# A change to a kernel

A Trainium2 kernel in Tile. Each change is traced through the code before it is run; then its result is given, and at the end why.

## The inputs

From the reference program:

~~~python
D_MODEL = 1024
BATCH = 1
SEQ = 256
DEPTH = 2
N_EVEN = (DEPTH + 1) // 2
N_ODD = DEPTH // 2
HEAD_DIM = 64
CONV_W = 3
A_W = D_MODEL // 2
B_W = D_MODEL - A_W
POOL_WINDOWS = (2, 4, 8, 16)
N_POOL = len(POOL_WINDOWS)
POOL_G = B_W // N_POOL
EV_IN_W = 3 * A_W + B_W
MIX_W = A_W + B_W
H_FOX = D_MODEL // (2 * HEAD_DIM)
H_MOBA = D_MODEL // (2 * HEAD_DIM)
H_ATT = H_FOX + H_MOBA
ATT_W = H_ATT * HEAD_DIM
OD_IN_W = 3 * ATT_W + H_FOX
ATTN_SCALE = HEAD_DIM ** -0.5
FOX_Q_BLOCK = 128
MOBA_BLOCK = 256
MOBA_TOPK = 3
MOBA_Q_CHUNK = 32
T5_BUCKETS = 32
T5_MAX_DIST = 128
FORGET_BIAS_INIT = 2.0
D_FF = 2816
RMS_EPS = 1e-6
kernel_name = "hybrid_conv_pool_fox_moba_trunk"
_drawn_inputs = setup_inputs
def setup_inputs(seed: int = 0) -> dict:
    key = jax.random.key(seed)
    ks = jax.random.split(key, 17)
    f32 = jnp.float32
    def nrm(k, shape, scale):
        return jax.random.normal(k, shape, f32) * scale
    out_scale = (2 * DEPTH) ** -0.5
    return {
        "x": nrm(ks[0], (BATCH, SEQ, D_MODEL), 1.0),
        "mix_norm_g": 1.0 + nrm(ks[1], (DEPTH, D_MODEL), 0.05),
        "ffn_norm_g": 1.0 + nrm(ks[2], (DEPTH, D_MODEL), 0.05),
        "final_norm_g": 1.0 + nrm(ks[3], (D_MODEL,), 0.05),
        "ev_w_in": nrm(ks[4], (N_EVEN, D_MODEL, EV_IN_W), D_MODEL ** -0.5),
        "ev_conv_w": nrm(ks[5], (N_EVEN, CONV_W, A_W), CONV_W ** -0.5),
        "ev_pool_w": nrm(ks[6], (N_EVEN, N_POOL, POOL_G, POOL_G), POOL_G ** -0.5),
        "ev_pool_scale": 1.0 + nrm(ks[7], (N_EVEN, B_W), 0.1),
        "ev_w_out": nrm(ks[8], (N_EVEN, MIX_W, D_MODEL), MIX_W ** -0.5 * out_scale),
        "od_w_in": nrm(ks[9], (N_ODD, D_MODEL, OD_IN_W), D_MODEL ** -0.5),
        "od_b_f": FORGET_BIAS_INIT + nrm(ks[10], (N_ODD, H_FOX), 0.5),
        "od_w_out": nrm(ks[11], (N_ODD, ATT_W, D_MODEL), ATT_W ** -0.5 * out_scale),
        "rel_bias": nrm(ks[12], (T5_BUCKETS, H_MOBA), 0.5),
        "ffn_w_in": nrm(ks[13], (DEPTH, D_MODEL, 2 * D_FF), D_MODEL ** -0.5),
        "ffn_conv_w": nrm(ks[14], (DEPTH, CONV_W, D_FF), CONV_W ** -0.5),
        "ffn_conv_b": nrm(ks[15], (DEPTH, D_FF), 0.02),
        "ffn_w_out": nrm(ks[16], (DEPTH, D_FF, D_MODEL), D_FF ** -0.5 * out_scale),
    }
def setup_inputs(seed=0):
    import zlib
    import numpy as np
    out = dict(_drawn_inputs(seed))
    spreads = {}
    factors = {'od_b_f': 20.175, 'ffn_conv_b': 7.556}
    for name, (base, spread) in spreads.items():
        noise = np.random.default_rng([zlib.crc32(name.encode()), seed]).standard_normal(out[name].shape)
        drawn = base * np.exp(spread * noise) if base else spread * noise
        out[name] = jnp.asarray(drawn.astype(out[name].dtype))
    for name, factor in factors.items():
        out[name] = (out[name] * factor).astype(out[name].dtype)
    return out
~~~

## The kernel

This version passes the check below.

~~~python
import math
from contextlib import ExitStack
import numpy as np
import concourse.bass as bass
import concourse.tile as tile
from concourse import mybir
from concourse.masks import make_identity
from concourse._compat import with_exitstack
F32 = mybir.dt.float32
F32R = mybir.dt.float32r
AF = mybir.ActivationFunctionType
ALU = mybir.AluOpType
PSUM = bass.MemoryType.PSUM
DRAM = bass.MemoryType.DRAM
P = 128
T = 256
D = 1024
NK = D // P
DFF = 2816
NF = DFF // P
NG = 4
GROUPS = (0, 2, 3, 1)
WINDOWS = (2, 4, 8, 16)
PAD = 16
NH = 8
NPAIR = 8
HD = 64
EPS = 1e-6
BIG = 1e30
LAG = 4
PRIO = 200
ORDERED = {mybir.EngineType.PE}
WARM = 4
BLK = 1024
STAGED = 8
SPLIT = 7
LOOK = 6
TAIL = 3
LEAD = 8
FIRST = LEAD + T + 512
V_MIX, V_FFN, V_FIN, V_EC, V_PS, V_FC, V_FB = 0, 16, 32, 40, 52, 56, 188
V_N = 232
@with_exitstack
def trunk(ctx, tc, a, out):
    nc = tc.nc
    pool = lambda name, bufs, **k: ctx.enter_context(tc.tile_pool(name=name, bufs=bufs, **k))
    ctx.enter_context(tc.manual_schedule(engines=ORDERED))
    const = pool("const", 1)
    stg = pool("stg", STAGED)
    wgt = pool("wgt", SPLIT)
    hgp = pool("hgp", 1)
    nrm = pool("nrm", 2)
    drp = pool("drp", 1, space=DRAM)
    psA = pool("psA", 4, space=PSUM)
    psB = pool("psB", 4, space=PSUM)
    order = [4, 5, 6, 7, 0, 1, 2, 3]
    ffn_steps = []
    for f in range(NF):
        ffn_steps.append(("in", f))
        if f >= LAG:
            ffn_steps.append(("out", f - LAG))
    last_steps = ffn_steps + [("out", f) for f in range(NF - LAG, NF - TAIL)]
    ffn_steps += [("out", f) for f in range(NF - LAG, NF - 2)]
    blocks = []
    def block(key, src):
        blocks.append((key, src))
    def even_in_blocks(j, kinds="xy"):
        for kind in kinds:
            for q in range(2):
                block(("e" + kind, j, q), a["ev_in"][GROUPS[j], "xy".index(kind), :, q * BLK:(q + 1) * BLK])
    def even_out_block(j):
        block(("eo", j), a["ev_out"][GROUPS[j % NG] + j // NG * NG])
    even_in_blocks(1)
    even_in_blocks(2)
    even_out_block(0)
    even_in_blocks(3, "x")
    even_out_block(NG)
    even_in_blocks(3, "y")
    for j in range(1, NG):
        even_out_block(j)
        even_out_block(j + NG)
    def ffn_blocks(l):
        steps, n = ((ffn_steps, 2), (last_steps, TAIL))[l]
        for kind, f in steps:
            if kind == "in":
                block(("fu", l, f), a["ff_in"][l, f, :, :BLK])
                block(("fg", l, f), a["ff_in"][l, f, :, BLK:])
            else:
                block(("fo", l, f), a["ff_out"][l, f])
        for f in range(NF - n, NF):
            block(("fo", l, f), a["ff_out"][l, f])
    ffn_blocks(0)
    def value_blocks(n):
        for q in range(4):
            block(("v", n, q), a["od_v"][n, :, q * BLK:(q + 1) * BLK])
    def query_key_blocks(p):
        block(("q", p), a["od_qk"][p, :, :BLK])
        block(("k", p), a["od_qk"][p, :, BLK:])
    value_blocks(0)
    query_key_blocks(order[0])
    value_blocks(1)
    for p in order[1:]:
        query_key_blocks(p)
    for p in order:
        block(("oo", p), a["od_out"][p])
    ffn_blocks(1)
    done = {}
    state = {"next": 0, "used": -1}
    def block_tiles(i):
        return (stg.tile([P, BLK], F32, tag="st", name=f"st{i}"),
                wgt.tile([P, BLK], F32R, tag="hi", name=f"hi{i}"),
                wgt.tile([P, BLK], F32R, tag="lo", name=f"lo{i}"))
    def cut(st, hi, lo, s, e):
        nc.scalar.copy(hi[:, s:e], st[:, s:e])
        nc.vector.tensor_sub(lo[:, s:e], st[:, s:e], hi.bitcast(F32)[:, s:e])
    def emit_block(i):
        key, src = blocks[i]
        st, hi, lo = block_tiles(i)
        piece = 512 if i < 2 else BLK
        for s in range(0, BLK, piece):
            nc.sync.dma_start(st[:, s:s + piece], src[:, s:s + piece])
            cut(st, hi, lo, s, s + piece)
        done[key] = (hi, lo)
    def small_block(pool_, src, name):
        cols = src.shape[-1]
        st = pool_.tile([P, cols], F32, name=name + "s")
        hi = pool_.tile([P, cols], F32R, name=name + "h")
        lo = pool_.tile([P, cols], F32R, name=name + "l")
        nc.sync.dma_start(st, src)
        cut(st, hi, lo, 0, cols)
        return hi, lo
    def ahead(n=LOOK):
        while state["next"] < min(state["used"] + 1 + n, len(blocks)):
            emit_block(state["next"])
            state["next"] += 1
    def weights(key):
        state["used"] = max(state["used"], place[key])
        ahead(0)
        return done.pop(key)
    place = {b[0]: i for i, b in enumerate(blocks)}
    dummy = const.tile([P, T], F32, name="dummy")
    nc.vector.memset(dummy, 0.0)
    pw_ = psA.tile([P, 512], F32, tag="ps", name="pwarm")
    for _ in range(WARM):
        nc.tensor.matmul(pw_[:, :T], dummy[:, :P], dummy, start=True, stop=True)
    vec = const.tile([P, V_N], F32, name="vec")
    ident = const.tile([P, P], F32, name="ident")
    make_identity(nc, ident)
    ones = const.tile([P, 1], F32, name="ones")
    nc.vector.memset(ones, 1.0)
    mhalf = const.tile([P, 2], F32, name="mhalf")
    nc.vector.memset(mhalf, -0.5)
    h = const.tile([P, NK, T], F32, name="h")
    def col(i):
        return vec[:, i:i + 1]
    def new_hg():
        t = hgp.tile([P, NK, 2, T], F32R, tag="hg", name="hg")
        return t[:, :, 0, :], t[:, :, 1, :], t
    def scaled_h(hg, b, g0):
        for k in (2 * b, 2 * b + 1):
            scaled_chunk(hg, k, g0)
    def scaled_chunk(hg, k, g0):
        g = col(g0 + k)
        nc.scalar.activation(hg[0][:, k, :], h[:, k, :], AF.Copy, scale=g)
        nc.vector.scalar_tensor_tensor(hg[1][:, k, :], h[:, k, :], g, hg[0].bitcast(F32)[:, k, :],
                                       op0=ALU.mult, op1=ALU.subtract)
    hg = new_hg()
    warm = const.tile([P, 1], F32, name="warm")
    nc.scalar.activation(warm, ones, AF.Square)
    class Stats:
        def __init__(self):
            self.sum = None
        def feed(self, b, h=h):
            sq = nrm.tile([P, 2, T], F32, tag="sq", name="sq")
            nc.scalar.activation(sq, h[:, 2 * b:2 * b + 2, :], AF.Square)
            if self.sum is None:
                self.sum = sq
            else:
                s = nrm.tile([P, 2, T], F32, tag="sqs", name="sqs")
                nc.gpsimd.tensor_add(s, self.sum, sq)
                self.sum = s
        def columns(self, ps):
            tot = nrm.tile([P, T], F32, tag="tot", name="tot", bufs=1)
            nc.gpsimd.tensor_add(tot, self.sum[:, 0, :], self.sum[:, 1, :])
            self.p = ps.tile([P, 512], F32, tag="ps", name="pst")
            for i in range(2):
                nc.tensor.matmul(self.p[:, i:i + 1], tot[:, i * P:(i + 1) * P], ones, start=True, stop=True)
            self.rcol = rstd(self.p)
            return self.rcol
        def rows(self):
            for i in range(2):
                nc.tensor.transpose(self.p[:, 256 + i * P:256 + (i + 1) * P],
                                    self.rcol[:, i:i + 1].to_broadcast([P, P]), ident)
            rrow = nrm.tile([P, T], F32, tag="rrow", name="rrow")
            nc.scalar.copy(rrow, self.p[:, 256:512])
            return rrow
    def rstd(p):
        var = nrm.tile([P, 2], F32, tag="var", name="var")
        nc.vector.tensor_scalar(var, p[:, 0:2], 1.0 / D, EPS, op0=ALU.mult, op1=ALU.add)
        rcol = nrm.tile([P, 2], F32, tag="rcol", name="rcol")
        nc.gpsimd.tensor_tensor(rcol, var, mhalf, op=ALU.pow)
        return rcol
    fs = ExitStack()
    fst = fs.enter_context(tc.tile_pool(name="fst", bufs=1))
    first = fst.tile([P, NK, FIRST], F32, name="first")
    w0h, w0l = ([wgt.tile([P, 2, 512], F32R, tag=t, name=f"{t}{m}_0") for m in range(4)] for t in ("hi", "lo"))
    x0 = first[:, :, LEAD:LEAD + T]
    w0 = first[:, :, LEAD + T:]
    resid = {"t": x0}
    rc = const.tile([P, PAD], F32, name="rc")
    for k in range(NK):
        for s, e in ((0, LEAD + T), (LEAD + T, FIRST)) if k == 0 else ((0, FIRST),):
            nc.sync.dma_start(first[:, k, s:e], a["first"][k, :, s:e])
    st = Stats()
    with tc.manual_schedule(engines={mybir.EngineType.Activation, mybir.EngineType.DVE}):
        for k in range(NK):
            g = first[:, k, 0:1]
            nc.scalar.activation(hg[0][:, k, :], x0[:, k, :], AF.Copy, scale=g)
            wh, wl = (t[k // 2][:, k % 2, :] for t in (w0h, w0l))
            if k == 0:
                nc.vector.tensor_copy(wh, w0[:, k, :])
            else:
                nc.scalar.copy(wh, w0[:, k, :])
            nc.vector.scalar_tensor_tensor(hg[1][:, k, :], x0[:, k, :], g, hg[0].bitcast(F32)[:, k, :],
                                           op0=ALU.mult, op1=ALU.subtract)
            nc.vector.tensor_sub(wl, w0[:, k, :], w0h[k // 2].bitcast(F32)[:, k % 2, :])
        for b in range(4):
            st.feed(b, x0)
    ahead(6)
    nc.sync.dma_start(vec, a["vec"])
    nc.sync.dma_start(rc, a["rcnt"])
    def mm3(o, wh, wl, xh, xl, start, stop, skip=False):
        nc.tensor.matmul(o, wh, xh, start=start, stop=False, skip_group_check=skip)
        nc.tensor.matmul(o, wh, xl, start=False, stop=False, skip_group_check=skip)
        nc.tensor.matmul(o, wl, xh, start=False, stop=stop, skip_group_check=skip)
    def in_chunk(o, w, hg, between=None):
        for k in range(NK):
            if k == NK // 2 and between is not None:
                between()
            s = k * P
            mm3(o, w[0][:, s:s + P], w[1][:, s:s + P], hg[0][:, k, :], hg[1][:, k, :], k == 0, k == NK - 1)
    def in_pair(z, at, hg, between=None):
        for k in range(NK):
            if k == NK // 2 and between is not None:
                between()
            for c in range(2):
                wh, wl = at(k, c)
                mm3(z[:, c, :], wh, wl, hg[0][:, k, :], hg[1][:, k, :], k == 0 and c == 0, k == NK - 1, skip=True)
    def in_halves(z, w, k, x, first=False, last=False):
        wh, wl = (t[:, k * P:(k + 1) * P] for t in w)
        nc.tensor.matmul(z, wh, x[:, k], start=first, stop=False, skip_group_check=True)
        nc.tensor.matmul(z[:, 1, :], wl, x[:, k, 0, :], start=False, stop=last, skip_group_check=True)
    def split(pool_, src, scale, name, bufs=None, between=None):
        kw = {} if bufs is None else {"bufs": bufs}
        hi = pool_.tile([P, T], F32R, tag=name + "h", name=name + "h", **kw)
        lo = pool_.tile([P, T], F32R, tag=name + "l", name=name + "l", **kw)
        if scale is None:
            nc.scalar.copy(hi, src)
        else:
            nc.scalar.activation(hi, src, AF.Copy, scale=scale)
        if between is not None:
            between()
        if scale is None:
            nc.vector.tensor_sub(lo, src, hi.bitcast(F32))
        else:
            nc.vector.scalar_tensor_tensor(lo, src, scale, hi.bitcast(F32), op0=ALU.mult, op1=ALU.subtract)
        return hi, lo
    class Acc:
        def __init__(self, ps):
            self.t = [ps.tile([P, 2, T], F32, tag="ps", name=f"acc{b}") for b in range(4)]
            self.first = [True] * NK
        def add(self, dc, w, y, last):
            o = self.t[dc // 2][:, dc % 2, :]
            s = dc * P
            mm3(o, w[0][:, s:s + P], w[1][:, s:s + P], y[0], y[1],
                self.first[dc] and dc % 2 == 0, last, skip=True)
            self.first[dc] = False
        def add_all(self, w, y):
            for dc in range(NK):
                self.add(dc, w, y, False)
    class TokenAcc:
        def __init__(self, ps):
            self.t = [[ps.tile([P, 512], F32, tag="ps", name=f"ta{i}{n}") for n in range(2)] for i in range(2)]
            for k in range(NK):
                for i in range(2):
                    nc.tensor.matmul(self.t[i][k // 4][:, (k % 4) * P:(k % 4 + 1) * P], h[:, k, i * P:(i + 1) * P],
                                     ident, is_transpose=True, start=k % 4 == 0, stop=False, skip_group_check=True)
        def add(self, i, n, w, y, last):
            s = slice(n * 512, (n + 1) * 512)
            yh, yl = (x[:, i * P:(i + 1) * P] for x in y)
            mm3(self.t[i][n], yh, yl, w[0][:, s], w[1][:, s], False, last, skip=True)
        def add_all(self, w, y):
            for i in range(2):
                for n in range(2):
                    self.add(i, n, w, y, False)
    def close(acc, tail, b, between=None):
        for dc in (2 * b, 2 * b + 1):
            if dc % 2 and between is not None:
                between()
            for i, (w, y) in enumerate(tail):
                acc.add(dc, w, y, i == len(tail) - 1)
        c = slice(2 * b, 2 * b + 2)
        nc.vector.tensor_add(h[:, c, :], acc.t[b], resid["t"][:, c, :])
    def boundary(acc, tail, g0):
        st = Stats()
        hg = new_hg()
        with tc.high_priority(offset=PRIO):
            for b in range(4):
                close(acc, tail, b)
                scaled_h(hg, b, g0)
        for b in range(4):
            st.feed(b)
        ahead()
        return st, hg
    def conv_a(t, u, w0, bias=None):
        if bias is None:
            nc.scalar.activation(t, u, AF.Copy, scale=col(w0 + 2))
        else:
            nc.scalar.activation(t, u, AF.Identity, scale=col(w0 + 2), bias=bias)
    def conv_b(t, u, w0):
        nc.vector.scalar_tensor_tensor(t[:, 1:], u[:, :T - 1], col(w0 + 1), t[:, 1:], op0=ALU.mult, op1=ALU.add)
        nc.vector.scalar_tensor_tensor(t[:, 2:], u[:, :T - 2], col(w0), t[:, 2:], op0=ALU.mult, op1=ALU.add)
    with tc.tile_pool(name="ev", bufs=2) as ev, tc.tile_pool(name="evc", bufs=1) as evc:
        n_lv = sum(i + 2 for i in range(NG))
        lv = evc.tile([P, n_lv, PAD + T], F32, name="lv")
        nc.gpsimd.memset(lv[:, :, 0:PAD], 0.0)
        ya, yb, pooled = {}, {}, {}
        def pool_sums(j, z):
            j = GROUPS[j]
            at = sum(i + 2 for i in range(j))
            nc.vector.tensor_mul(lv[:, at, PAD:], z, rrow)
            for i in range(j + 1):
                s = 1 << i
                nc.gpsimd.tensor_add(lv[:, at + i + 1, PAD:], lv[:, at + i, PAD:], lv[:, at + i, PAD - s:PAD + T - s])
        def pool_less(j):
            j = GROUPS[j]
            at = sum(i + 2 for i in range(j))
            us, cur = lv[:, at, PAD:], at + j + 1
            w = WINDOWS[j]
            pp = ev.tile([P, T], F32, tag="pp", name="pp")
            nc.vector.scalar_tensor_tensor(pp[:, w - 1:], lv[:, cur, PAD + w - 1:], 1.0 / w, us[:, w - 1:],
                                           op0=ALU.mult, op1=ALU.subtract)
            nc.vector.tensor_mul(pp[:, :w - 1], lv[:, cur, PAD:PAD + w - 1], rc[:, :w - 1])
            nc.vector.tensor_sub(pp[:, :w - 1], pp[:, :w - 1], us[:, :w - 1])
            pooled[GROUPS.index(j)] = split(ev, pp, None, "pp_", bufs=3)
        def pool_map(j):
            zp = psA.tile([P, 2, T], F32, tag="ps", name="zp")
            ph = pooled.pop(j)
            g = GROUPS[j]
            mm3(zp[:, 0, :], pwb[0][:, g * P:(g + 1) * P], pwb[1][:, g * P:(g + 1) * P], ph[0], ph[1], True, True)
            yb[j] = split(ev, zp[:, 0, :], col(V_PS + g), "yb", bufs=4)
        def conv_half(j, zx, zy):
            cv = ev.tile([P, T], F32, tag="cv", name="cv")
            nc.vector.tensor_mul(cv, zx[:, 1, :], rrow2)
            nc.vector.tensor_mul(cv, zy[:, 0, :], cv)
            t = ev.tile([P, T], F32, tag="t", name="t")
            conv_a(t, cv, V_EC + 3 * GROUPS[j])
            gb = ev.tile([P, T], F32, tag="gb", name="gb")
            nc.vector.tensor_mul(gb, zy[:, 1, :], rrow)
            conv_b(t, cv, V_EC + 3 * GROUPS[j])
            y = ev.tile([P, T], F32, tag="y", name="y")
            nc.vector.tensor_mul(y, t, gb)
            ya[j] = split(ev, y, None, "ya", bufs=4)
        def even_add(j):
            acc.add_all(weights(("eo", j)), ya[j] if j < NG else yb[j - NG])
            ahead()
        rows_box = []
        def even_in(kind, j, between=None):
            z = (psB if j == 1 else psA).tile([P, 2, T], F32, tag="ps", name="z" + kind)
            w = [weights(("e" + kind, j, q)) for q in range(2)]
            def at(k, c):
                b = (k % 4) * 256 + c * P
                return w[k // 4][0][:, b:b + P], w[k // 4][1][:, b:b + P]
            in_pair(z, at, hg, between)
            return z
        zx0, zy0 = (psA.tile([P, 2, T], F32, tag="ps", name="z" + kind) for kind in "xy")
        for k in range(NK):
            products = [(w, x, c) for c in range(4) for w, x in ((w0h, 0), (w0h, 1), (w0l, 0))]
            if k == 0:
                products = [(w, x, c) for w, x in ((w0h, 0), (w0h, 1), (w0l, 0)) for c in range(4)]
            for n, (w, x, c) in enumerate(products):
                nc.tensor.matmul((zx0, zy0)[c // 2][:, c % 2, :], w[k // 2][:, k % 2, c * P:(c + 1) * P], hg[x][:, k, :],
                                 start=k == 0 and w is w0h and x == 0 and c % 2 == 0,
                                 stop=k == NK - 1 and w is w0l, skip_group_check=True)
        pwb = small_block(evc, a["ev_pw"], "pw")
        zx = even_in("x", 1)
        st.columns(psB)
        zy = even_in("y", 1, lambda: rows_box.append(st.rows()))
        rrow = rows_box[0]
        rrow2 = evc.tile([P, T], F32, name="rrow2")
        nc.vector.tensor_mul(rrow2, rrow, rrow)
        pool_sums(0, zx0[:, 0, :])
        conv_half(0, zx0, zy0)
        pool_less(0)
        pool_sums(1, zx[:, 0, :])
        ahead()
        conv_half(1, zx, zy)
        pool_less(1)
        ahead()
        zx = even_in("x", 2)
        pool_sums(2, zx[:, 0, :])
        ahead()
        zy = even_in("y", 2)
        conv_half(2, zx, zy)
        pool_less(2)
        pool_map(0)
        acc = Acc(psB)
        ahead()
        even_add(0)
        pool_map(1)
        zx = even_in("x", 3)
        pool_sums(3, zx[:, 0, :])
        ahead()
        even_add(NG)
        pool_map(2)
        zy = even_in("y", 3)
        conv_half(3, zx, zy)
        pool_less(3)
        ahead()
        even_add(1)
        even_add(NG + 1)
        pool_map(3)
        even_add(2)
        even_add(NG + 2)
        tail = [(weights(("eo", NG - 1)), ya[NG - 1]), (weights(("eo", 2 * NG - 1)), yb[NG - 1])]
        st, hg = boundary(acc, tail, V_FFN)
    resid["t"] = h
    fs.close()
    def ffn(l, st, hg, ps_z, ps_acc, kind_acc, end, aside=None):
        with tc.tile_pool(name=f"ff{l}", bufs=2) as fp:
            acc = None
            ready = {}
            rrow = None
            early = []
            def new_z():
                return [ps_z.tile([P, 2, T], F32, tag="ps", name=f"z{c}") for c in "ug"]
            def added(z):
                zs = fp.tile([P, 2, T], F32, tag="zs", name="zs", bufs=3)
                zb = fp.tile([P, 2, T], F32, tag="zb", name="zb")
                for c in range(2):
                    nc.scalar.copy(zb[:, c, :], z[c][:, 1, :])
                    nc.vector.tensor_add(zs[:, c, :], z[c][:, 0, :], zb[:, c, :])
                return zs
            def gate(f, zs):
                nc.vector.tensor_mul(zs, zs, rrow[:, None, :].to_broadcast([P, 2, T]))
                t = fp.tile([P, T], F32, tag="t", name="t")
                conv_a(t, zs[:, 0, :], V_FC + (l * NF + f) * 3, bias=col(V_FB + l * NF + f))
                conv_b(t, zs[:, 0, :], V_FC + (l * NF + f) * 3)
                s = fp.tile([P, T], F32, tag="s", name="s")
                nc.scalar.activation(s, t, AF.Silu)
                y = fp.tile([P, T], F32, tag="y", name="y")
                nc.vector.tensor_mul(y, s, zs[:, 1, :])
                ready[f] = split(fp, y, None, "y_", bufs=LAG + 2)
            steps, n = ((ffn_steps, 2), (last_steps, TAIL))[l]
            for kind, f in steps:
                if kind == "out":
                    if acc is None:
                        acc = kind_acc(ps_acc)
                    acc.add_all(weights(("fo", l, f)), ready.pop(f))
                    ahead()
                    continue
                wu, wg = weights(("fu", l, f)), weights(("fg", l, f))
                z = new_z()
                if f == 0:
                    for k in range(NK):
                        for c in range(2):
                            in_halves(z[c], (wu, wg)[c], k, hg[2], k == 0, k == NK - 1)
                    early = added(z)
                    ahead()
                    continue
                for c in range(2):
                    for k in range(NK):
                        in_halves(z[c], (wu, wg)[c], k, hg[2], k == 0, k == NK - 1)
                    if f == 1 and c == 0:
                        st.columns(ps_acc)
                    if f == 2 and c == 0:
                        rrow = st.rows()
                        for b in range(2):
                            gate(b, (early, zs)[b])
                zs = added(z)
                if f >= 2:
                    gate(f, zs)
                ahead()
                if aside is not None and f == 2:
                    aside(ps_acc)
            tail = [(weights(("fo", l, k)), ready.pop(k)) for k in range(NF - n, NF)]
            return end(acc, tail)
    rowd = drp.tile([NH, 384], F32, name="rowd")
    def t5_rows(ps):
        relb = const.tile([32, NH], F32, name="relb")
        nc.gpsimd.dma_start(relb, a["rel_bias"])
        hot = nrm.tile([P, T], F32, tag="tot", name="hot", bufs=1)
        nc.gpsimd.dma_start(hot[:32, :], a["hot"])
        prow = ps.tile([P, 512], F32, tag="ps", name="prow")
        nc.tensor.matmul(prow[:NH, :T], relb, hot[:32, :], start=True, stop=True)
        row = nrm.tile([P, 2, T], F32, tag="sq", name="row")
        row = row.rearrange("p a b -> p (a b)")[:NH, :384]
        nc.gpsimd.memset(row[:, :P - 1], BIG)
        nc.vector.tensor_copy(row[:, P - 1:383], prow[:NH, :T])
        nc.gpsimd.memset(row[:, 383:], BIG)
        nc.gpsimd.dma_start(rowd, row)
    st, hg = ffn(0, st, hg, psA, psB, Acc, lambda acc, tail: boundary(acc, tail, V_MIX + NK), t5_rows)
    with tc.tile_pool(name="od", bufs=2) as od, tc.tile_pool(name="odc", bufs=1) as odc:
        bf = odc.tile([NH, 1], F32, name="bf")
        nc.gpsimd.dma_start(bf, a["od_b_f"])
        va = [odc.tile([P, D], F32, name=f"va{i}") for i in range(2)]
        def values(n):
            pv = [psA.tile([P, 512], F32, tag="ps", name=f"pv{i}") for i in range(2)]
            for q in range(4):
                w = weights(("v", n, q))
                for kk in range(2):
                    k = q * 2 + kk
                    for i in range(2):
                        xh, xl = (x[:, k, i * P:(i + 1) * P] for x in hg[:2])
                        wh, wl = (x[:, kk * 512:(kk + 1) * 512] for x in w)
                        nc.tensor.matmul(pv[i], xh, wh, start=k == 0, stop=False)
                        nc.tensor.matmul(pv[i], xh, wl, start=False, stop=False)
                        nc.tensor.matmul(pv[i], xl, wh, start=False, stop=k == NK - 1)
                    if n == 0 and k == 6:
                        st.columns(psA)
                ahead()
            for i in range(2):
                nc.scalar.activation(va[i][:, n * 512:(n + 1) * 512], pv[i], AF.Copy, scale=st.rcol[:, i:i + 1])
        values(0)
        wf = small_block(odc, a["od_f"], "wf")
        pf = psA.tile([P, 512], F32, tag="ps", name="pf")
        for k in range(NK):
            mm3(pf[:NH, :T], wf[0][:, k * NH:(k + 1) * NH], wf[1][:, k * NH:(k + 1) * NH],
                hg[0][:, k, :], hg[1][:, k, :], k == 0, k == NK - 1)
        rrow = st.rows()
        rq = odc.tile([P, T], F32, name="rq")
        nc.vector.tensor_scalar(rq, rrow, -(HD ** -0.5), None, op0=ALU.mult)
        xg = odc.tile([NH, T], F32, name="xg")
        nc.vector.tensor_mul(xg, pf[:NH, :T], rrow[:NH, :])
        nc.vector.tensor_scalar(xg, xg, bf, None, op0=ALU.add)
        ab = odc.tile([NH, T], F32, name="ab")
        nc.vector.scalar_tensor_tensor(ab, xg, -1.0, xg, op0=ALU.mult, op1=ALU.max)
        nc.scalar.activation(ab, ab, AF.Exp, scale=-1.0)
        nc.scalar.activation(ab, ab, AF.Ln, bias=1.0)
        fc = odc.tile([NH, 2, P + T], F32, name="fc")
        nc.gpsimd.memset(fc[:, :, :P], 0.0)
        nc.vector.scalar_tensor_tensor(fc[:, 0, P:], xg, 0.0, ab, op0=ALU.min, op1=ALU.subtract)
        cur = 0
        for i in range(8):
            s = 1 << i
            nc.gpsimd.tensor_add(fc[:, 1 - cur, P:], fc[:, cur, P:], fc[:, cur, P - s:P + T - s])
            cur = 1 - cur
        fd = drp.tile([NH, T], F32, name="fd")
        nc.gpsimd.dma_start(fd, fc[:, cur, P:])
        fq = odc.tile([P, 2 * NH], F32, name="fq")
        def f_columns():
            pq = psA.tile([P, 512], F32, tag="ps", name="pq")
            for i in range(2):
                nc.tensor.transpose(pq[:, i * NH:(i + 1) * NH], fc[:, cur, P + i * P:P + (i + 1) * P],
                                    ident[:NH, :NH])
            nc.vector.tensor_copy(fq, pq[:, :2 * NH])
        def pair_bias(p):
            b = od.tile([P, 2, T], F32, tag="bias", name="bias", bufs=3)
            if p < 4:
                s = fd[:, :]
                src = bass.AP(tensor=s.tensor, offset=s.offset + 2 * p * T, ap=[[0, P], [T, 2], [1, T]])
            else:
                s = rowd[:, :]
                src = bass.AP(tensor=s.tensor, offset=s.offset + (2 * p - NH) * 384, ap=[[1, P], [384, 2], [1, T]])
            nc.gpsimd.dma_start(b, src)
            return b
        def fox_bias(hh, fbh):
            nb = od.tile([P, 384], F32, tag="nb", name="nb")
            nc.gpsimd.tensor_scalar(nb[:, :T], fbh, fq[:, NH + hh:NH + hh + 1], None, op0=ALU.subtract)
            nc.gpsimd.tensor_scalar(nb[:, T:], fbh[:, :P], fq[:, hh:hh + 1], None, op0=ALU.subtract)
            nc.gpsimd.affine_select(nb[:, P:].rearrange("p (a b) -> p a b", a=2),
                                    nb[:, P:].rearrange("p (a b) -> p a b", a=2),
                                    pattern=[[0, 2], [-1, P]], compare_op=ALU.is_ge, fill=BIG, base=0,
                                    channel_multiplier=1)
            return nb[:, :T], nb[:, T:]
        def bias_of(p):
            b = pair_bias(p)
            if p < 4:
                return [fox_bias(2 * p + s, b[:, s, :]) for s in range(2)]
            return [(b[:, s, ::-1], b[:, s, P - 1::-1]) for s in range(2)]
        def scores(qs, ks, bias):
            pr2 = []
            sums = []
            ps = [psB.tile([P, 512], F32, tag="ps", name=f"ps_s{s}") for s in range(2)]
            for q, e in ((slice(P, T), slice(0, T)), (slice(0, P), slice(T, T + P))):
                for n, (x, y) in enumerate(((0, 0), (0, 1), (1, 0))):
                    for s in range(2):
                        r = slice(s * HD, (s + 1) * HD)
                        nc.tensor.matmul(ps[s][:, e], qs[x][r, q], ks[y][r, :e.stop - e.start], start=n == 0, stop=n == 2)
            for s in range(2):
                n1, n0 = bias[s]
                lg = od.tile([P, 384], F32, tag="lg", name="lg")
                mx = od.tile([P, 2], F32, tag="mx", name="mx")
                nc.vector.tensor_tensor_reduce(lg[:, :T], ps[s][:, :T], n1, 1.0, 3e38, op0=ALU.add, op1=ALU.min,
                                               accum_out=mx[:, 0:1])
                nc.vector.tensor_tensor_reduce(lg[:, T:], ps[s][:, T:T + P], n0, 1.0, 3e38, op0=ALU.add, op1=ALU.min,
                                               accum_out=mx[:, 1:2])
                sm = od.tile([P, 2], F32, tag="sm", name="sm")
                pr = od.tile([P, 384], F32, tag="pr", name="pr", bufs=4)
                nc.scalar.activation(pr[:, :T], lg[:, :T], AF.Exp, scale=-1.0, bias=mx[:, 0:1], accum_out=sm[:, 0:1])
                nc.scalar.activation(pr[:, T:], lg[:, T:], AF.Exp, scale=-1.0, bias=mx[:, 1:2], accum_out=sm[:, 1:2])
                sums.append(sm)
                pr2.append(pr)
            for sm, pr in zip(sums, pr2):
                rs = od.tile([P, 2], F32, tag="rs", name="rs")
                nc.vector.reciprocal(rs, sm)
                nc.vector.tensor_scalar(pr[:, :T], pr[:, :T], rs[:, 0:1], None, op0=ALU.mult)
                nc.vector.tensor_scalar(pr[:, T:], pr[:, T:], rs[:, 1:2], None, op0=ALU.mult)
            return pr2
        def turn(pr2):
            out2 = []
            for pr in pr2:
                pt = psB.tile([P, 512], F32, tag="ps", name="ps_t")
                nc.tensor.transpose(pt[:, 0:P], pr[:, T:], ident)
                nc.tensor.transpose(pt[:, P:2 * P], pr[:, 0:P], ident)
                nc.tensor.transpose(pt[:, 2 * P:3 * P], pr[:, P:2 * P], ident)
                ptb = od.tile([P, 384], F32, tag="ptb", name="ptb")
                nc.scalar.copy(ptb, pt[:, :384])
                out2.append(ptb)
            return out2
        def mix(p, ptbs):
            po = psB.tile([P, 512], F32, tag="ps", name="po")
            for s, ptb in enumerate(ptbs):
                hh = 2 * p + s
                o = po[s * HD:(s + 1) * HD]
                nc.tensor.matmul(o[:, :T], va[0][:, hh * HD:(hh + 1) * HD], ptb[:, :T], start=True, stop=False)
                nc.tensor.matmul(o[:, P:T], va[1][:, hh * HD:(hh + 1) * HD], ptb[:, T:], start=False, stop=True)
            ready[p] = split(od, po[:, :T], None, "yo", bufs=8)
        ready = {}
        def queries(p, between=None):
            z = psA.tile([P, 512], F32, tag="ps", name="zq")
            in_chunk(z[:, :T], weights(("q", p)), hg, between)
            qf = od.tile([P, T], F32, tag="qf", name="qf")
            nc.vector.tensor_mul(qf, z[:, :T], rq)
            ahead()
            return split(od, qf, None, "qs")
        def keys(p, between=None):
            z = psA.tile([P, 512], F32, tag="ps", name="zk")
            in_chunk(z[:, :T], weights(("k", p)), hg, between)
            kf = od.tile([P, T], F32, tag="kf", name="kf")
            nc.vector.tensor_mul(kf, z[:, :T], rrow)
            ahead()
            return split(od, kf, None, "ks")
        qs, ks, pr, pb, turned = {}, {}, {}, {}, {}
        def score(i):
            pr[i] = scores(qs.pop(i), ks.pop(i), pb.pop(i))
        def turn_at(i):
            if i >= 0:
                turned[i] = turn(pr.pop(i))
        def mix_at(i):
            if i >= 0:
                mix(order[i], turned.pop(i))
        for i, p in enumerate(order):
            pb[i] = bias_of(p)
            qs[i] = queries(p, lambda: turn_at(i - 2))
            if i >= 1:
                score(i - 1)
            ks[i] = keys(p, lambda: mix_at(i - 2))
            if i == 0:
                values(1)
            if i == 2:
                f_columns()
        acc = Acc(psA)
        def odd_add(i):
            acc.add_all(weights(("oo", order[i])), ready[order[i]])
        odd_add(0)
        turn_at(NPAIR - 2)
        score(NPAIR - 1)
        odd_add(1)
        mix_at(NPAIR - 2)
        odd_add(2)
        turn_at(NPAIR - 1)
        odd_add(3)
        mix_at(NPAIR - 1)
        odd_add(4)
        odd_add(5)
        tail = [(weights(("oo", p)), ready[p]) for p in order[-2:]]
        st, hg = boundary(acc, tail, V_FFN + NK)
    def final(acc, tail):
        with tc.tile_pool(name="fin", bufs=1) as fin:
            gb = fin.tile([P, D], F32, name="gb")
            gsrc = a["gfin"]
            nc.gpsimd.dma_start(gb, bass.AP(tensor=gsrc.tensor, offset=gsrc.offset, ap=[[0, P], [1, D]]))
            sums = fin.tile([P, 2, 2], F32, name="sums")
            junk = fin.tile([P, 512], F32, name="junk")
            hg_ = fin.tile([P, 2, 512], F32, name="hg_")
            o = fin.tile([P, 2, D], F32, name="o")
            var = fin.tile([P, 2], F32, name="var")
            rcol = fin.tile([P, 2], F32, name="rcol")
            def products(i, n):
                for m, (w, y) in enumerate(tail):
                    acc.add(i, n, w, y, m == len(tail) - 1)
                nc.scalar.activation(junk, acc.t[i][n], AF.Square, accum_out=sums[:, i, n:n + 1])
                if n == 0:
                    nc.vector.tensor_mul(hg_[:, i, :], acc.t[i][0], gb[:, :512])
                    nc.vector.tensor_scalar(var[:, i:i + 1], sums[:, i, 0:1], 1.0 / D, EPS, op0=ALU.mult, op1=ALU.add)
            def send(i, queue):
                r, v = rcol[:, i:i + 1], var[:, i:i + 1]
                nc.vector.scalar_tensor_tensor(v, sums[:, i, 1:2], 1.0 / D, v, op0=ALU.mult, op1=ALU.add)
                nc.gpsimd.tensor_tensor(r, v, mhalf[:, 0:1], op=ALU.pow)
                nc.vector.scalar_tensor_tensor(o[:, i, 512:], acc.t[i][1], r, gb[:, 512:], op0=ALU.mult, op1=ALU.mult)
                nc.scalar.activation(o[:, i, :512], hg_[:, i, :], AF.Copy, scale=r)
                queue.dma_start(out[i, :, :512], o[:, i, :512])
                nc.sync.dma_start(out[i, :, 512:], o[:, i, 512:])
            products(0, 0)
            products(0, 1)
            products(1, 0)
            send(0, nc.sync)
            products(1, 1)
            send(1, nc.scalar)
    def ordered_final(acc, tail):
        with tc.manual_schedule(engines={mybir.EngineType.Activation, mybir.EngineType.DVE}):
            final(acc, tail)
    ffn(1, st, hg, psB, psA, TokenAcc, ordered_final)
def _t5_bucket():
    dist = np.arange(T)
    exact = 16
    d = np.maximum(dist, 1).astype(np.float32)
    lg = exact + (np.log(d / np.float32(exact)) / np.float32(math.log(128 / exact)) * np.float32(16)).astype(np.int32)
    return np.where(dist < exact, dist, np.minimum(lg, 31))
def _layout(i):
    def chunks(w):
        k, f = w.shape
        return w.reshape(k // P, P, f // P, P).transpose(2, 1, 0, 3).reshape(f // P, P, k)
    def cols(v):
        return v.reshape(-1, P).T
    a = {}
    fcw = i["ffn_conv_w"].reshape(2, 3, NF, P).transpose(3, 0, 2, 1).reshape(P, -1)
    ecw = i["ev_conv_w"][0].reshape(3, NG, P).transpose(2, 1, 0).reshape(P, -1)
    a["vec"] = np.concatenate([cols(i["mix_norm_g"]), cols(i["ffn_norm_g"]), cols(i["final_norm_g"]), ecw,
                               cols(i["ev_pool_scale"][0]), fcw, cols(i["ffn_conv_b"])], axis=1)
    e = chunks(i["ev_w_in"][0])
    e = np.stack([e[12:16], e[4:8], e[8:12], e[0:4]]).reshape(4, NG, P, NK, P)
    f = np.zeros((NK, P, FIRST), np.float32)
    f[:, :, 0] = i["mix_norm_g"][0].reshape(NK, P)
    f[:, :, LEAD:LEAD + T] = i["x"][0].T.reshape(NK, P, T)
    f[:, :, LEAD + T:] = e[:, GROUPS[0]].transpose(2, 1, 0, 3).reshape(NK, P, 4 * P)
    a["first"] = f
    a["ev_in"] = e.reshape(2, 2, NG, P, NK, P).transpose(2, 0, 3, 4, 1, 5).reshape(NG, 2, P, 2 * D)
    a["ev_pw"] = i["ev_pool_w"][0].transpose(1, 0, 2).reshape(P, NG * P)
    a["ev_out"] = i["ev_w_out"][0].reshape(NK, P, D)
    ff = []
    for l in range(2):
        c = chunks(i["ffn_w_in"][l])
        ff.append(np.concatenate([c[:NF], c[NF:]], axis=2))
    a["gfin"] = i["final_norm_g"].reshape(1, D)
    a["ff_in"] = np.stack(ff)
    a["ff_out"] = i["ffn_w_out"].reshape(2, NF, P, D)
    w = i["od_w_in"][0]
    c = chunks(w[:, :2 * D])
    a["od_qk"] = np.concatenate([c[:NK], c[NK:]], axis=2)
    a["od_v"] = w[:, 2 * D:3 * D].reshape(NK, P, 2, 512).transpose(2, 1, 0, 3).reshape(2, P, NK * 512)
    a["od_f"] = w[:, 3 * D:].reshape(NK, P, NH).transpose(1, 0, 2).reshape(P, NK * NH)
    a["od_out"] = i["od_w_out"][0].reshape(NK, P, D)
    a["od_b_f"] = i["od_b_f"].reshape(NH, 1)
    a["rel_bias"] = i["rel_bias"]
    hot = np.zeros((32, T), np.float32)
    hot[_t5_bucket(), np.arange(T)] = -1.0
    a["hot"] = hot
    a["rcnt"] = np.broadcast_to((1.0 / np.arange(1, PAD + 1)).astype(np.float32), (P, PAD))
    return a
def kernel(**inputs):
    import concourse.bacc as _bacc
    from concourse.bass_utils import run_bass_kernel_spmd as _run
    inputs = {k: np.asarray(v) for k, v in inputs.items()}
    nc = _bacc.Bacc("TRN2", target_bir_lowering=False, num_devices=1)
    arrays, aps = {}, {}
    for name, v in _layout(inputs).items():
        v = np.ascontiguousarray(v)
        arrays[f"in_{name}"] = v
        aps[name] = nc.dram_tensor(f"in_{name}", v.shape, mybir.dt.from_np(v.dtype), kind="ExternalInput").ap()
    out = nc.dram_tensor("out", (2, P, D), F32, kind="ExternalOutput").ap()
    with tile.TileContext(nc) as tc:
        trunk(tc, aps, out)
    r = _run(nc, [arrays], core_ids=[0])
    return np.asarray(r.results[0]["out"]).reshape(1, T, D)
~~~

## The check

Each version is built for the chip and then run in the instruction-level simulator with its race detector on. The run must end, and the outputs must be finite and agree with the reference within bounds. A version can fail by a data race, a semaphore race, a deadlock, NaN or inf, wrong values, a read of memory that it has not written, or a refusal by the build. The simulator fills memory that was never written with NaN and refuses most reads of bytes that still belong to an earlier tile. Tile gives a tile its slot at its first write; tiles of one tag take their slots in the order in which the code first writes them, while other ready work may be reordered; a deadlock over slots is found when the kernel is built. The race detector takes semaphore waits and drains, with what follows from them, as order. Queue order serves between TensorE's matmuls and transposes, except in the row-tile case below; on another engine it does not order a compute instruction's write after an earlier compute instruction's read, whatever the distance. It also counts as data races, when nothing orders them, two engines on one PSUM bank and 32-partition quadrant, reads included; two matmuls from different row tiles of one tiling mode into one bank and quadrant; and two Pool instructions in which different Q7 cores both read or both write the same 16 partitions, the cores being counted from each operand's start partition. A wait on an engine's compute instruction covers its earlier compute instructions. Most reads of SBUF or PSUM bytes last written under another tensor's name are refused, padding included.

## Change 1, to the kernel above

~~~diff
--- before.py
+++ after.py
@@ -250,6 +250,34 @@
         wh, wl = (t[:, k * P:(k + 1) * P] for t in w)
         nc.tensor.matmul(z, wh, x[:, k], start=first, stop=False, skip_group_check=True)
         nc.tensor.matmul(z[:, 1, :], wl, x[:, k, 0, :], start=False, stop=last, skip_group_check=True)
+    ROWS = (slice(0, P // 2), slice(P // 2, P))
+    turns = {"last": None, "token": None}
+    def sync(ins, to):
+        tc.add_manual_dep(ins, to.name, mybir.DependencyInfo(mybir.DependencyClass.Sync, mybir.DependencyReason.DATA),
+                          reason="row halves take turns at a bank")
+    def row_mm(half, o, w, x, start, stop):
+        ins = nc.tensor.matmul(o, w[ROWS[half]], x[ROWS[half]], start=start, stop=stop, skip_group_check=True).ins
+        if turns["token"] is not None:
+            sync(ins, turns["token"])
+            turns["token"] = None
+        turns["last"] = ins
+    def turn_ends():
+        token = nc.gpsimd.nop().ins
+        sync(token, turns["last"])
+        return token
+    def in_rows(zs, ws, x, first, last):
+        for k in range(NK):
+            for lo in (0, 1):
+                for half, (z, w) in enumerate(zip(zs, ws)):
+                    wk = w[lo][:, k * P:(k + 1) * P]
+                    if lo:
+                        row_mm(half, z[:, 1, :], wk, x[:, k, 0, :], False, last and k == NK - 1)
+                    else:
+                        row_mm(half, z, wk, x[:, k], first and k == 0, False)
+    def mm3_rows(os, ss, ms, start):
+        for n, (i, j) in enumerate(((0, 0), (0, 1), (1, 0))):
+            for half in range(2):
+                row_mm(half, os[half], ss[half][i], ms[half][j], start[half] and n == 0, False)
     def split(pool_, src, scale, name, bufs=None, between=None):
         kw = {} if bufs is None else {"bufs": bufs}
         hi = pool_.tile([P, T], F32R, tag=name + "h", name=name + "h", **kw)
@@ -278,6 +306,16 @@
         def add_all(self, w, y):
             for dc in range(NK):
                 self.add(dc, w, y, False)
+        def add_rows(self, w, y, units):
+            for u in units:
+                bs = [(u + v) % 4 for v in (0, 2)]
+                for c in range(2):
+                    dcs = [2 * b + c for b in bs]
+                    mm3_rows([self.t[b][:, c, :] for b in bs],
+                             [[x[:, dc * P:(dc + 1) * P] for x in w] for dc in dcs], (y, y),
+                             [self.first[dc] and c == 0 for dc in dcs])
+                    for dc in dcs:
+                        self.first[dc] = False
     class TokenAcc:
         def __init__(self, ps):
             self.t = [[ps.tile([P, 512], F32, tag="ps", name=f"ta{i}{n}") for n in range(2)] for i in range(2)]
@@ -293,6 +331,11 @@
             for i in range(2):
                 for n in range(2):
                     self.add(i, n, w, y, False)
+        def add_rows(self, w, y, units):
+            at = [divmod((u + v) % 4, 2) for u in units for v in (0, 2)]
+            for pair in zip(at[::2], at[1::2]):
+                mm3_rows([self.t[i][n] for i, n in pair], [[x[:, i * P:(i + 1) * P] for x in y] for i, n in pair],
+                         [[x[:, n * 512:(n + 1) * 512] for x in w] for i, n in pair], (False, False))
     def close(acc, tail, b, between=None):
         for dc in (2 * b, 2 * b + 1):
             if dc % 2 and between is not None:
@@ -452,15 +495,32 @@
                 nc.vector.tensor_mul(y, s, zs[:, 1, :])
                 ready[f] = split(fp, y, None, "y_", bufs=LAG + 2)
             steps, n = ((ffn_steps, 2), (last_steps, TAIL))[l]
+            tokens = {}
+            def out_half(n, w, y):
+                turns["token"] = tokens.pop("out", None)
+                acc.add_rows(w, y, range(2 * n, 2 * n + 2))
+                tokens["out"] = turn_ends()
             for kind, f in steps:
                 if kind == "out":
-                    if acc is None:
-                        acc = kind_acc(ps_acc)
-                    acc.add_all(weights(("fo", l, f)), ready.pop(f))
-                    ahead()
+                    if f >= NF - LAG:
+                        acc.add_all(weights(("fo", l, f)), ready.pop(f))
+                        ahead()
                     continue
                 wu, wg = weights(("fu", l, f)), weights(("fg", l, f))
                 z = new_z()
+                if f >= LAG:
+                    if acc is None:
+                        acc = kind_acc(ps_acc)
+                    in_rows(z, (wu, wg), hg[2], True, False)
+                    token = turn_ends()
+                    w, y = weights(("fo", l, f - LAG)), ready.pop(f - LAG)
+                    out_half(0, w, y)
+                    turns["token"] = token
+                    in_rows(z[::-1], (wg, wu), hg[2], False, True)
+                    gate(f, added(z))
+                    out_half(1, w, y)
+                    ahead()
+                    continue
                 if f == 0:
                     for k in range(NK):
                         for c in range(2):
~~~

### Trace

1. The diff, hunk by hunk.
- Hunk 1 adds `ROWS`, `turns`, `sync`, `row_mm`, `turn_ends`, `in_rows`, `mm3_rows`: matmuls on partitions 0-63 or 64-127 of both operands, a GpSimd `nop` as token, manual Sync edges.
- Hunk 2 adds `Acc.add_rows`: banks `acc0..acc3`, pairs `(u, u+2) % 4`.
- Hunk 3 adds `TokenAcc.add_rows`: banks `ta00..ta11`, same pairing.
- Hunk 4 adds `tokens` and `out_half`, skips the "out" steps with f < 18, and gives "in" steps with f ≥ 4 a new path. It touches the z tiles (tag `ps`), tags `hi`/`lo` (7 slots), `y_h`/`y_l` (6 slots), `zs`, `zb`.

2. Operands and the rule they fall under. `w[ROWS[half]]` is [64,128] and `x[ROWS[half]]` is [64,512] or [64,256]; both start at partition 0 or both at 64. The Trainium skill, "TensorE: Matmul & The Clock Gate", states that the row position follows the operands' start partition, at 0/32/64/96, so half 0 and half 1 are different row tiles and both starts are legal. Outputs are 128 partitions by at most 512 fp32, one bank. The check counts two row tiles of one tiling mode writing one bank and quadrant as a race unless a wait or an explicit drain orders them; every output covers all four quadrants. Each change of half on a bank therefore needs a wait or an explicit drain.

3. Banks for one step f. With zu = `z[0]`, zg = `z[1]`:
- A, `in_rows(z, (wu, wg), ..., True, False)`: half 0 into zu, half 1 into zg; 32 matmuls; last one is half 1 into `zg[:, 1, :]`. Token T1 waits on it.
- B, `out_half(0)`: u=0 gives banks [0,2], u=1 gives [1,3]. Half 0 writes banks 0,1; half 1 writes 2,3. Token O0.
- C, `in_rows(z[::-1], (wg, wu), ...)`: half 0 into zg, half 1 into zu.
- D, `out_half(1)`: u=2 gives [2,0], u=3 gives [3,1]. Half 0 writes 2,3; half 1 writes 0,1. Token O1.
Within one phase no bank receives both halves.

4. Is every swap of halves guarded? `row_mm` attaches the token to the first matmul of the phase and clears it.
- C against A: `turns["token"] = token` puts T1 on the first matmul of C (half 0 into zg). T1 waits on the last matmul of A, and a wait on an engine's compute instruction covers its earlier compute instructions. TensorE is in `ORDERED`, so later matmuls of C, half 1 into zu among them, issue behind that wait.
- D against B: `tokens.pop("out")` gives O0, placed on the first matmul of D.
- B of step f+1 against D of step f: `tokens.pop("out")` gives O1.
- B at f=4: the pop returns None; no half-row write into these tiles precedes it.
The skill's page "PSUM — Partial Sum Buffer" warns that an increment on a trailing `nop` is no completion signal. Here the `nop` is on GpSimd and itself waits on the matmul through `sync(token, turns["last"])`, so the increment that counts sits on the producer. How the builder lowers an edge added after issue is not printed.

5. Mixed modes at the ends. After D at f=21, `add_all` and the tail use full 128-row matmuls on the same banks with no token; in layer 1 the `TokenAcc` seeding transposes precede B at f=4. The check's rule names row tiles of one tiling mode; a 128-row matmul is another mode, and queue order serves between TensorE instructions there. A reused z slot changes row tile across trips (zu ended with half 1, the new zu begins with half 0), but `added(z)` reads both banks and the new tile's first write waits for that release.

6. Written-bits and sums for z. In A at k=0, lo=0, `start=True` writes the whole bank [P,2,T] for zu and for zg separately, so each bank is cleared once and all 512 columns are set. C has `first=False` and adds. zu ends with rows 0-63 of wu (A) plus rows 64-127 of wu (C, `zip(z[::-1], (wg, wu))` index 1); zg has rows 64-127 then 0-63 of wg. Column block 0 holds wh·xh, block 1 holds wh·xl + wl·xh, as in `in_halves`. The full contraction is reached.

7. Written-bits for `Acc` (layer 0, f=4). u=0, c=0: dcs [0,4], `first` true, start on n=0 clears banks 0 and 2. c=1: dcs [1,5], start false, bits clear, n=0 overwrites, n=1,2 add. u=1 does the same for [2,6] and [3,7]. In D all `first` are false: u=2 gives dcs [4,0], so half 0 adds to dc 4 and half 1 to dc 0, completing both. `mm3_rows` takes `ss[half][i]` = w hi/lo and `ms[half][j]` = y hi/lo: hh, hl, lh, as in `mm3`. For `TokenAcc`, B pairs (0,0)/(1,0) and (0,1)/(1,1), D pairs (1,0)/(0,0) and (1,1)/(0,1); starts are all false and add onto the seed, whose transposes are unchanged and still issued after "in" 3.

8. Coverage of f. In steps f=4..21 the new path consumes `fo` 0..17. The listed "out" steps 0..17 are skipped; "out" 18,19 (layer 0) or 18 (layer 1) pass `f >= NF - LAG`; the tail takes 20,21 or 19,20,21. All 22 are added once. `acc` exists from f=4. `ready[0]` is set at f=2, `ready[3]` at f=3. `y_` slots: at `gate(f)` the live tiles are f-4..f, five of six. `out_half`'s `n` is a parameter and leaves the tail's `n` alone.

9. Slots of `hi`/`lo`: can the interleave close a cycle? Block order per step is fu f, fg f, fo f-4, the same as the order of `weights` calls. With fu f = block i, A and C read i, i+1; B and D read i+2. At most three blocks are live on TensorE at once. `ahead()` after D emits up to i+8; with seven slots, i+7 and i+8 need two earlier blocks released, and i and i+1, whose last readers are in C, already issued, give them. Step f+1 needs i+3..i+5, which depend on i-4..i-2, read in earlier steps. The old path called `ahead()` between fg and fo; without it, fo f-4 = i+2 was already emitted by the previous step's look of 6. No cut waits on a later matmul.

10. PSUM slots and the GpSimd queue. z uses two of four slots per step, so two steps fit; the four acc tiles take `ps_acc` at the same point as before, after `pst` and `prow` are read. The tokens on GpSimd wait only on matmuls issued earlier. Of the `t5_rows` work on GpSimd (f=2), the last DMA depends on `prow`, a matmul issued before f=4. `hg[2]`, `rrow` and the weights are all written before these reads, under the same names. `added(z)` reads zu and zg after C through tracked dependencies, ScalarE first and VectorE behind `zb`. No SBUF space is added.

11. Weighing. Arithmetic, written-bits and slot counts close. The riskiest new access is half 1 writing zu in C, and half 1 writing bank 0 in D, after half 0 wrote them; these are closed by `sync(ins, turns["token"])` on the phase's first matmul together with `sync(token, turns["last"])`. Residual risk lies in the builder's handling of the `nop` edges, in 64-row float32r matmuls, and in the unguarded step from half-row to full-row writes at f=21. The printed lines show no certain fault, and the forecast is a pass.

Verdict before the run: it passes the check (chance of passing: 66 in 100).

### Result

The version passed the check.

## Why change 1 passed

A near version failed with a data race:

~~~text
PsumBankConflict: PSUM bank conflict (core 0): PE WRITE(acc2_1453) and the earlier PE WRITE(acc2_1453) both use PSUM bank 6, partitions 0-31, and nothing orders them: the earlier instruction is PE instruction #767 and engine PE is only synchronized with PE instructions through #697. PSUM collision: two Tensor Engine matmuls from different row tiles (stationary operands at SBUF partitions 64 and 0, tiling mode 64x128) write the same PSUM bank quadrant (partitions 0-127 and 0-127) without ordering. The PE array runs different row tiles of one tiling mode concurrently; on trn2 this is NRT error 1004 (PSUM_COLLISION) at 4 or more fp32 columns per matmul and silently wrong sums at 1-2 columns.
[cut]
~~~

From that version to this one (the hunks that bear on the fault; one other is left out):

~~~diff
--- before.py
+++ after.py
@@ -252,18 +252,31 @@
         nc.tensor.matmul(z[:, 1, :], wl, x[:, k, 0, :], start=False, stop=last, skip_group_check=True)
     ROWS = (slice(0, P // 2), slice(P // 2, P))
+    turns = {"last": None, "token": None}
+    def sync(ins, to):
+        tc.add_manual_dep(ins, to.name, mybir.DependencyInfo(mybir.DependencyClass.Sync, mybir.DependencyReason.DATA),
+                          reason="row halves take turns at a bank")
+    def row_mm(half, o, w, x, start, stop):
+        ins = nc.tensor.matmul(o, w[ROWS[half]], x[ROWS[half]], start=start, stop=stop, skip_group_check=True).ins
+        if turns["token"] is not None:
+            sync(ins, turns["token"])
+            turns["token"] = None
+        turns["last"] = ins
+    def turn_ends():
+        token = nc.gpsimd.nop().ins
+        sync(token, turns["last"])
+        return token
     def in_rows(zs, ws, x, first, last):
         for k in range(NK):
             for lo in (0, 1):
-                for z, w, r in zip(zs, ws, ROWS):
-                    wk = w[lo][r, k * P:(k + 1) * P]
+                for half, (z, w) in enumerate(zip(zs, ws)):
+                    wk = w[lo][:, k * P:(k + 1) * P]
                     if lo:
-                        nc.tensor.matmul(z[:, 1, :], wk, x[r, k, 0, :], start=False, stop=last and k == NK - 1,
-                                         skip_group_check=True)
+                        row_mm(half, z[:, 1, :], wk, x[:, k, 0, :], False, last and k == NK - 1)
                     else:
-                        nc.tensor.matmul(z, wk, x[r, k], start=first and k == 0, stop=False, skip_group_check=True)
+                        row_mm(half, z, wk, x[:, k], first and k == 0, False)
     def mm3_rows(os, ss, ms, start):
         for n, (i, j) in enumerate(((0, 0), (0, 1), (1, 0))):
-            for o, st_, mv, r, go in zip(os, ss, ms, ROWS, start):
-                nc.tensor.matmul(o, st_[i][r], mv[j][r], start=go and n == 0, stop=False, skip_group_check=True)
+            for half in range(2):
+                row_mm(half, os[half], ss[half][i], ms[half][j], start[half] and n == 0, False)
     def split(pool_, src, scale, name, bufs=None, between=None):
         kw = {} if bufs is None else {"bufs": bufs}
@@ -294,13 +307,14 @@
             for dc in range(NK):
                 self.add(dc, w, y, False)
-        UNITS = 8
         def add_rows(self, w, y, units):
             for u in units:
-                dcs = [u // 4 + 2 * ((u + v) % 4) for v in (0, 2)]
-                mm3_rows([self.t[dc // 2][:, dc % 2, :] for dc in dcs],
-                         [[x[:, dc * P:(dc + 1) * P] for x in w] for dc in dcs], (y, y),
-                         [self.first[dc] and dc % 2 == 0 for dc in dcs])
-                for dc in dcs:
-                    self.first[dc] = False
+                bs = [(u + v) % 4 for v in (0, 2)]
+                for c in range(2):
+                    dcs = [2 * b + c for b in bs]
+                    mm3_rows([self.t[b][:, c, :] for b in bs],
+                             [[x[:, dc * P:(dc + 1) * P] for x in w] for dc in dcs], (y, y),
+                             [self.first[dc] and c == 0 for dc in dcs])
+                    for dc in dcs:
+                        self.first[dc] = False
     class TokenAcc:
         def __init__(self, ps):
@@ -479,27 +496,29 @@
                 ready[f] = split(fp, y, None, "y_", bufs=LAG + 2)
             steps, n = ((ffn_steps, 2), (last_steps, TAIL))[l]
-            def out_step(f, between=None):
-                nonlocal acc
-                if acc is None:
-                    acc = kind_acc(ps_acc)
-                w, y, n = weights(("fo", l, f)), ready.pop(f), acc.UNITS
-                acc.add_rows(w, y, range(n // 2))
-                if between is not None:
-                    between()
-                acc.add_rows(w, y, range(n // 2, n))
-                ahead()
+            tokens = {}
+            def out_half(n, w, y):
+                turns["token"] = tokens.pop("out", None)
+                acc.add_rows(w, y, range(2 * n, 2 * n + 2))
+                tokens["out"] = turn_ends()
             for kind, f in steps:
                 if kind == "out":
                     if f >= NF - LAG:
-                        out_step(f)
+                        acc.add_all(weights(("fo", l, f)), ready.pop(f))
+                        ahead()
                     continue
                 wu, wg = weights(("fu", l, f)), weights(("fg", l, f))
                 z = new_z()
                 if f >= LAG:
+                    if acc is None:
+                        acc = kind_acc(ps_acc)
                     in_rows(z, (wu, wg), hg[2], True, False)
-                    def rest():
-                        in_rows(z[::-1], (wg, wu), hg[2], False, True)
-                        gate(f, added(z))
-                    out_step(f - LAG, rest)
+                    token = turn_ends()
+                    w, y = weights(("fo", l, f - LAG)), ready.pop(f - LAG)
+                    out_half(0, w, y)
+                    turns["token"] = token
+                    in_rows(z[::-1], (wg, wu), hg[2], False, True)
+                    gate(f, added(z))
+                    out_half(1, w, y)
+                    ahead()
                     continue
                 if f == 0:
~~~

The weakest place is a PSUM bank that changes from one row half to the other. The deciding rule, given by the message and by the Trainium skill, "PSUM — Partial Sum Buffer": different row tiles of one tiling mode may not write one bank and quadrant without ordering.

In the near version, `dcs = [u // 4 + 2 * ((u + v) % 4) for v in (0, 2)]` gives [0,4], [2,6], [4,0], [6,2] for u=0..3, all in one `add_rows` call. Bank `dc // 2` = 2 takes half 1 at u=0 and half 0 at u=2, with only queue order between them. That fits the message: `acc2_1453`, stationary operands at partitions 64 and 0; likely that pair.

The passing version has two protections. `bs = [(u + v) % 4 for v in (0, 2)]` with `range(2 * n, 2 * n + 2)` keeps each bank on one half per call: banks [0,2], [1,3], then [2,0], [3,1]. Each swap waits through `sync(token, turns["last"])` and `sync(ins, turns["token"])`.

The swap `in_rows(z[::-1], (wg, wu), ...)` stands in both versions; here `turns["token"] = token` guards it. Regrouping without tokens is not run. The simulator pass settles nothing about the chip.

The trace in hindsight. One clause of step 10 is false: the acc tiles do not take `ps_acc` "at the same point as before". `acc = kind_acc(ps_acc)` now stands ahead of `in_rows` at f=4, so in layer 1 the `TokenAcc` transposes are issued before the matmuls of "in" 4, where the old path issued them after. The slip is harmless, because `pst` and `prow` belong to steps f=1 and f=2. Steps 3 and 4 decided it: one half per bank in each phase, and a token on each swap inside a trip and between trips of the acc banks. Step 4 rested on unprinted lowering of the manual edges and said so; step 5 rested on the check's wording "of one tiling mode". The pass settles, for the simulator only, the three doubts of step 11: the `nop` edges count as order, 64-row float32r matmuls build, and the tokenless move to 128-row matmuls after f=21 raises no conflict. The near message confirms the risk ranked first.

To carry over. When a matmul's contraction is split into row halves that accumulate into shared PSUM tiles, list bank by half in issue order and check that every change of half on a bank has a semaphore wait or an explicit drain behind the earlier matmul, since queue order on TensorE does not cover row tiles of one tiling mode.
